# A change to a kernel

A Trainium2 kernel in raw Bass. Each change is traced through the code before it is run; then its result is given, and at the end why.

## The inputs

From the reference program:

~~~python
D_MODEL = 1024
BATCH = 1
SEQ = 512
DEPTH = 1
D_MIX = D_MODEL
M_HEADS = 4
M_HEAD_DIM = 128
D_MLSTM = M_HEADS * M_HEAD_DIM
D_GMLP = D_MIX - D_MLSTM
G_GROUPS = 4
G_DIM = D_GMLP // G_GROUPS
CHUNK = 128
CONV_K = 4
N_EXPERTS = 32
TOP_K = 4
D_FF = D_MODEL
SWIGLU_LIMIT = 7.0
SWIGLU_ALPHA = 1.702
MOE_BLOCK = 128
EPS = 1e-6
PROJ_SIZES = (D_MLSTM, D_MLSTM, D_MLSTM, D_MLSTM, M_HEADS, M_HEADS, D_GMLP, D_GMLP)
D_PROJ = sum(PROJ_SIZES)
kernel_name = "hybrid_mlstm_gmlp_moe"
_drawn_inputs = setup_inputs
def setup_inputs(seed: int = 0) -> dict:
    key = jax.random.key(seed)
    ks = jax.random.split(key, 24)
    nrm = lambda k, shape, s: jax.random.normal(k, shape, jnp.float32) * s
    L = DEPTH
    return {
        "x": nrm(ks[0], (BATCH, SEQ, D_MODEL), 1.0),
        "norm1_gain": 1.0 + nrm(ks[1], (L, D_MODEL), 0.05),
        "w_in": nrm(ks[2], (L, D_MODEL, D_PROJ), D_MODEL ** -0.5),
        "conv_qk": nrm(ks[3], (L, CONV_K, 2 * D_MLSTM), CONV_K ** -0.5),
        "b_igate": nrm(ks[4], (L, M_HEADS), 0.1),
        "b_fgate": jnp.linspace(3.0, 6.0, M_HEADS, dtype=jnp.float32)[None] + nrm(ks[5], (L, M_HEADS), 0.1),
        "mlstm_norm_gain": 1.0 + nrm(ks[6], (L, M_HEADS, M_HEAD_DIM), 0.05),
        "gmlp_ln_gain": 1.0 + nrm(ks[7], (L, D_GMLP), 0.05),
        "w_spatial": nrm(ks[8], (L, G_GROUPS, CHUNK, CHUNK), CHUNK ** -0.5),
        "b_spatial": 1.0 + nrm(ks[9], (L, G_GROUPS, CHUNK), 0.1),
        "gmlp_out_gain": 1.0 + nrm(ks[10], (L, D_GMLP), 0.05),
        "w_out": nrm(ks[11], (L, D_MIX, D_MODEL), D_MIX ** -0.5),
        "norm2_gain": 1.0 + nrm(ks[12], (L, D_MODEL), 0.05),
        "w_router": nrm(ks[13], (L, D_MODEL, N_EXPERTS), D_MODEL ** -0.5),
        "b_router": nrm(ks[14], (L, N_EXPERTS), 0.01),
        "w_up": nrm(ks[15], (L, N_EXPERTS, D_MODEL, 2 * D_FF), D_MODEL ** -0.5),
        "b_up": nrm(ks[16], (L, N_EXPERTS, 2 * D_FF), 0.02),
        "w_down": nrm(ks[17], (L, N_EXPERTS, D_FF, D_MODEL), D_FF ** -0.5),
        "b_down": nrm(ks[18], (L, N_EXPERTS, D_MODEL), 0.02),
        "final_gain": 1.0 + nrm(ks[19], (D_MODEL,), 0.05),
    }
def setup_inputs(seed=0):
    import zlib
    import numpy as np
    out = dict(_drawn_inputs(seed))
    spreads = {}
    factors = {'b_igate': 64.0, 'b_up': 6.246, 'b_down': 7.218}
    for name, (base, spread) in spreads.items():
        noise = np.random.default_rng([zlib.crc32(name.encode()), seed]).standard_normal(out[name].shape)
        drawn = base * np.exp(spread * noise) if base else spread * noise
        out[name] = __import__('jax').numpy.asarray(drawn.astype(out[name].dtype))
    for name, factor in factors.items():
        out[name] = (out[name] * factor).astype(out[name].dtype)
    return out
~~~

## The kernel

This version passes the check below. Parts that the changes do not touch are left out, as marked.

~~~python
import concourse.bass as bass
from concourse import mybir
from contextlib import ExitStack
f32 = mybir.dt.float32
f16 = mybir.dt.float16
i32 = mybir.dt.int32
u32 = mybir.dt.uint32
ALU = mybir.AluOpType
ACT = mybir.ActivationFunctionType
AXX = mybir.AxisListType.X
P = 128
T = 512
D = 1024
NT = T // P
NK = D // P
H = 4
HD = 128
DH = H * HD
NE = 32
TOPK = 4
BT = 32
NBMAX = T * TOPK // BT + NE
NROW = (T + BT) * H
YROW = (T * TOPK + BT) * H
QC = D // H
# ... lines 26 to 29 left out
def hybrid_layer(nc, x, norm1_gain, w_in, conv_qk, b_igate, b_fgate, mlstm_norm_gain, gmlp_ln_gain,
# ... lines 31 to 33 left out
    with ctx:
        def sb(name, shape, dt=f32):
            return ctx.enter_context(nc.sbuf_tensor(name, shape, dt))
        def sem(name):
            return ctx.enter_context(nc.semaphore(name))
# ... lines 39 to 44 left out
        W = [sb("W0", [P, WSZ]), sb("W1", [P, WSZ])]
# ... lines 46 to 51 left out
        ident = sb("ident", [P, P])
        n2g = sb("n2g", [P, NK])
        idx_tab = sb("idx_tab", [P, NBMAX], u32)
        gate_tab = sb("gate_tab", [P, NBMAX + 1])
        order_tab = sb("order_tab", [P, NE], i32)
        base_tab = sb("base_tab", [P, NE + 3], i32)
        idx_g = sb("idx_g", [P, 1], u32)
# ... lines 59 to 65 left out
        xg, xT, ysb = m(QC), m(QC), m(QC)
# ... lines 67 to 86 left out
        st = m(64)
        R = W[1]
# ... lines 89 to 100 left out
        G = R[:, 18456:24576]
# ... lines 102 to 108 left out
        n2row = [G[:, 2040:2552], G[:, 4620:5132]]
# ... lines 110 to 123 left out
        S = W[0][:, 2 * UPH:3 * UPH]
        xres = S[:, 0:4096].rearrange("p (c n) -> p c n", c=NT)
# ... lines 126 to 134 left out
        def r(n):
            off[0] += n
            return R[:, off[0] - n:off[0]]
# ... lines 138 to 140 left out
        gate = r(16).rearrange("p (c k) -> p c k", c=NT)
        gsum = r(4)
        grec = r(4)
        OH = r(512).rearrange("p (c k e) -> p c k e", c=NT, k=TOPK)
        OHD = r(512).rearrange("p (c k e) -> p c k e", c=NT, k=TOPK)
        Mk = r(128).rearrange("p (c e) -> p c e", c=NT)
        pos = r(128).rearrange("p (c e) -> p c e", c=NT)
        iota_i = r(96).bitcast(i32)
        iota_f = r(96)
        tokm_i = r(16).bitcast(i32)
        tokm = r(16)
        part_i = r(4).bitcast(i32)
        partf = r(4)
        ones = r(128)
        stri = r(128)
        tre = r(36)
        cnt = r(8)
        cnt_i = cnt.bitcast(i32)
        nbb = r(128 + NE)
# ... lines 160 to 169 stand in the diff
        lo16, hi16 = r(8).bitcast(f16), r(8).bitcast(f16)
        U16 = r(256).bitcast(f16).rearrange("p (a t) -> p a t", a=16)
        UT16 = r(256).bitcast(f16).rearrange("p (a t) -> p a t", a=16)
        G16 = r(768).bitcast(f16).rearrange("p (a g) -> p a g", a=16)
        Ug = r(512).rearrange("p (a t) -> p a t", a=16)
        tok_s, gate_s = r(48).bitcast(f16)[0:BT, :], r(96)[0:BT, :]
# ... lines 176 to 193 stand in the diff
        s_grp = sems("s_grp", 6)
        s_wo, s_xres = sem("s_wo"), sem("s_xres")
        s_const, s_gpart, s_gparte = sem("s_const"), sem("s_gpart"), sem("s_gparte")
        s_xsq, s_xs, s_xT, s_xTe = sem("s_xsq"), sem("s_xs"), sem("s_xT"), sem("s_xTe")
# ... lines 198 to 210 left out
        s_hT, s_hTe, s_out, s_h, s_h2, s_hs = (sem("s_hT"), sem("s_hTe"), sem("s_out"), sem("s_h"), sem("s_h2"),
                                              sem("s_hs"))
        s_nT, s_nTe, s_lg, s_lge = sem("s_nT"), sem("s_nTe"), sem("s_lg"), sem("s_lge")
# ... lines 214 to 226 stand in the diff
        m_u = sems("m_u", 4)
        m_z, m_gl, m_sg, m_lc, m_t, m_act, m_aT = (sem(n) for n in ("m_z", "m_gl", "m_sg", "m_lc", "m_t", "m_act",
                                                                   "m_aT"))
        m_yh = sem("m_yh")
        m_y, m_yb, m_ys, m_sc, m_is, m_ig = sem("m_y"), sem("m_yb"), sem("m_ys"), sem("m_sc"), sem("m_is"), sem("m_ig")
# ... lines 232 to 237 left out
            def link(ins):
                n[0] += 1
                ins.then_inc(ch[name], 1)
                eng.wait_ge(ch[name], n[0])
# ... lines 242 to 252 left out
        def load_bias_up(eng, par, e):
            src = b_up[0, e].rearrange("e (a j c) -> (e j) a c", j=H, c=128)
            eng.dma_start(bias_up[par][0:P:BT, :].rearrange("p (a c) -> p a c", c=128), src).then_inc(s_bu[par], 16)
        def load_bias_dn(eng, par, e):
            src = b_down[0, e].rearrange("e (j c) -> (e j) c", j=H)
            eng.dma_start(bias_dn[par][0:P:BT, :], src).then_inc(s_bd[par], 16)
        block = ctx.enter_context(nc.Block())
        @block.sync
        def _(sp):
# ... lines 262 to 277 left out
            sp.dma_start(yrow[0:T * TOPK * H, :].rearrange("(p r) (a n) -> p (r a) n", p=P, n=128),
                         yzero.unsqueeze(1).broadcast_to([P, T * TOPK * H * 2 // P, 128])).then_inc(s_yclear, 16)
            sp.wait_ge(s_proj, 24)
            for c in range(NT):
                sp.dma_start(xres[:, c, :], x[0, P * c:P * (c + 1), :]).then_inc(s_xres, 16)
            def first(par, n):
                load_piece(sp, par, n, slice(par, par + 1))
            first(0, 0)
            first(0, 1)
# ... lines 287 to 289 left out
            for n in range(2):
                sp.dma_start(n2row[n], norm2_gain[:, 512 * n:512 * (n + 1)].broadcast_to([P, 512])).then_inc(s_n2row, 16)
            first(1, 1)
            first(1, 4)
            sp.wait_ge(s_hTe, 2 * NT)
# ... lines 295 to 311 stand in the diff
            first(1, 3)
            with sp.Fori(1, NE // 2) as i:
                for par in range(2):
                    e = bass.ts(sp.value_load(order_tab[0:1, bass.ts(2 * i + par, 1)], min_val=0, max_val=NE - 1), 1)
                    done = sp.value_load(base_tab[0:1, bass.ts(2 * i + (par - 1), 1)], min_val=1, max_val=NBMAX - 1)
                    for n in range(6):
                        sp.wait_ge((*m_u, m_yh, m_y)[n], done)
# ... lines 319 to 330 left out
            done = sp.value_load(base_tab[0:1, NE - 1:NE], min_val=NE - 1, max_val=NBMAX - 2)
            plain = sp.value_load(base_tab[0:1, NE - 2:NE - 1], min_val=NE - 2, max_val=NBMAX - 3)
            sp.wait_ge(m_u[3], done)
# ... lines 334 to 336 left out
            for c in range(NT):
                rows = slice(P * H * TOPK * c, P * H * TOPK * (c + 1))
                sp.dma_start(yfin[:, c, :], yrow[rows, :].rearrange("(p r) n -> p (r n)", r=H * TOPK))\
# ... lines 340 to 342 left out
            sp.dma_start(grow, final_gain.rearrange("(a n) -> a n", a=1).broadcast_to([P, D])).then_inc(s_late, 16)
            sp.wait_ge(f_ready, 1)
            for c in range(NT):
                rows = slice(P * H * c, P * H * (c + 1))
# ... lines 347 to 352 left out
        def _(pool):
# ... lines 354 to 376 left out
            pool.affine_select(out=wspT.rearrange("p (g t) -> p g t", g=H), in_=wspT.rearrange("p (g t) -> p g t", g=H),
                               compare_op=ALU.is_ge, fill=0.0, base=0,
                               pattern=[[0, H], [1, P]], channel_multiplier=-1).then_inc(s_wspm, 1)
            def heads(c):
                pool.wait_ge(s_lsq, H * (c + 1))
                rstd(st[:, 24:28], HD, s_lr)
            def gate_in(c):
                pool.wait_ge(s_vsq, c + 1)
                rstd(st[:, 16 + c:17 + c], DH, s_vr)
            def gate_out(c):
                pool.wait_ge(s_hsq, c + 1)
                rstd(st[:, 20 + c:21 + c], DH, s_hsr)
# ... lines 389 to 394 left out
            pool.memset(misc[:, BIAS0:BIAS0 + 2 * (512 + QC)], 0.0).then_inc(s_bz, 1)
            pool.iota(iota_i, pattern=[[1, NBMAX]], base=0, channel_multiplier=0).then_inc(s_rc, 1)
            pool.iota(tokm_i, pattern=[[TOPK * P, NT], [1, TOPK]], base=-TOPK * T, channel_multiplier=TOPK)\
                .then_inc(s_rc, 1)
            pool.iota(part_i[:, 0:1], pattern=[[0, 1]], base=0, channel_multiplier=1).then_inc(s_rc, 1)
            pool.memset(ones, 1.0).then_inc(s_rc, 1)
            pool.memset(ones16, 1.0).then_inc(s_rc, 1)
            pool.memset(zrow, 0.0).then_inc(s_rc, 1)
            link(pool.memset(stri, 1.0))
            link(pool.affine_select(out=stri, in_=stri, compare_op=ALU.is_gt, fill=0.0, base=0,
                                    pattern=[[1, P]], channel_multiplier=-1))
            pool.tensor_copy(stri16, stri).then_inc(s_rc, 1)
            link(pool.memset(tre, 1.0))
            pool.affine_select(out=tre, in_=tre, compare_op=ALU.is_gt, fill=0.0, base=0,
                               pattern=[[1, 36]], channel_multiplier=-1).then_inc(s_rc, 1)
            pool.wait_ge(s_rc, 8)
            pool.dma_start(hsrow[T * H:NROW, :], zrow).then_inc(s_trash, 16)
            for c in range(NT):
                pool.wait_ge(s_h2, c + 1)
                rstd(st[:, 40 + c:41 + c], D, s_hr)
# ... lines 415 to 424 stand in the diff
                    .then_inc(m_xg, 16)
            def scatter(g):
                pool.tensor_copy(idx_s[:], idx_y[:, bass.ts(g, 1)]).then_inc(m_is, 1)
# ... lines 428 to 430 left out
                pool.indirect_dma_start(out=yrow, out_offset=bass.IndirectOffsetOnAxis(ap=idx_s[:, 0:1], axis=0),
                                        in_=ysb, in_offset=None).then_inc(m_sc, 16)
            def scatter_add(g):
                pool.tensor_copy(idx_s[:], idx_tab[:, bass.ts(g, 1)]).then_inc(m_is, 1)
                pool.wait_ge(m_is, g + 1)
                pool.wait_ge(m_ys, g + 1)
# ... lines 437 to 448 stand in the diff
            gather(3)
            pool.wait_ge(s_ytab, 1)
            pool.wait_ge(s_yclear, 16)
            scatter(0)
            with pool.Fori(4, add_from + 3) as g:
                pool.wait_ge(m_xT, g)
                pool.nop(nofuse=True)
                gather(g)
# ... lines 457 to 459 left out
            with pool.If_lt(pool.to_reg(add_from + 2), pool.to_reg(total)):
                with pool.Fori(add_from + 3, total + 1) as g:
                    pool.wait_ge(m_xT, g)
                    pool.nop(nofuse=True)
                    gather(g)
# ... lines 465 to 467 left out
            for back in (2, 1):
                g = pool.value_load(base_tab[0:1, NE + back:NE + back + 1], min_val=NE - back, max_val=NBMAX - 1 - back)
                pool.wait_ge(m_sc, 16 * g)
                pool.nop(nofuse=True)
# ... lines 472 to 478 stand in the diff
                pool.wait_ge(f_sq, c + 1)
                rstd(st_f[:, c:c + 1], D, f_r)
        @block.scalar
        def _(act):
# ... lines 483 to 489 left out
            for c in range(NT):
                act.wait_ge(s_tile[c], 16)
                act.activation(qkT[:, 2 * c:2 * c + 2, :], xin[:, c, :].rearrange("p (a n) -> p a n", a=2), ACT.Square,
                               accum_out=st[:, c:c + 1]).then_inc(s_xsq, 1)
            act.dma_start(bg[:, 0:4], b_igate.broadcast_to([P, H])).then_inc(s_gb, 16)
            act.dma_start(bg[:, 4:8], b_fgate.broadcast_to([P, H])).then_inc(s_gb, 16)
            act.dma_start(lng, gmlp_ln_gain.broadcast_to([P, DH])).then_inc(s_small, 16)
            act.dma_start(rb, b_router.broadcast_to([P, NE])).then_inc(s_small, 16)
# ... lines 498 to 534 left out
            def squares_vg(c):
                act.wait_ge(s_vnm, c + 1)
                after_squares()
                act.activation(vsqj, vg[:, c, :], ACT.Square, bias=st[:, 12 + c:13 + c],
                               accum_out=st[:, 16 + c:17 + c]).then_inc(s_vsq, 1)
                squares[0] = (s_vsq, c + 1)
            def squares_gating(c):
                act.wait_ge(s_hg, c + 1)
                after_squares()
                act.activation(vsqj, hcat[:, c, DH:D], ACT.Square, accum_out=st[:, 20 + c:21 + c]).then_inc(s_hsq, 1)
# ... lines 545 to 553 left out
            def squares_heads(c):
                act.wait_ge(s_xc, c + 1)
                after_squares()
                for h in range(H):
                    act.activation(vsqj[:, HD * h:HD * (h + 1)], hcat[:, c, HD * h:HD * (h + 1)], ACT.Square,
                                   accum_out=st[:, 24 + h:25 + h]).then_inc(s_lsq, 1)
                squares[0] = (s_lsq, H * (c + 1))
            def squares_h(c):
# ... lines 562 to 564 left out
                act.activation(sq1k, xres[:, c, :], ACT.Square, accum_out=st[:, 40 + c:41 + c]).then_inc(s_h2, 1)
                act.wait_ge(s_hr, c + 1)
                act.wait_ge(s_hpre, 2 * c + 2)
                act.activation(HS[:, c % 2, :], HS[:, c % 2, :], ACT.Copy, scale=st[:, 40 + c:41 + c]).then_inc(s_hs, 1)
                act.wait_ge(s_hs, c + 1)
                rows = slice(P * H * c, P * H * (c + 1))
                act.dma_start(hsrow[rows, :].rearrange("(p j) n -> p (j n)", j=H), HS[:, c % 2, :])\
                    .then_inc(s_rowst[c % 2], 16)
                act.dma_start(hres[rows, :].rearrange("(p j) n -> p (j n)", j=H), xres[:, c, :]).then_inc(s_hst, 16)
# ... lines 574 to 588 left out
            act.activation(gate, gate, ACT.Exp).then_inc(s_ex, 1)
            act.wait_ge(s_ug, 1)
            act.activation(G32, G16, ACT.Copy).then_inc(s_g32, 1)
            act.wait_ge(s_tab, 1)
            total = act.value_load(base_tab[0:1, NE:NE + 1], min_val=NE, max_val=NBMAX - 1)
# ... lines 594 to 602 left out
        def _(dve):
# ... lines 604 to 607 left out
            def x_norm(c):
                dve.wait_ge(s_xr, c + 1)
                V.tensor_scalar(xin[:, c, :], xin[:, c, :], st[:, c:c + 1], None, ALU.mult).then_inc(s_xs, 1)
# ... lines 611 to 634 left out
            V.scalar_tensor_tensor(lf.rearrange("p (c h) -> p c h", c=NT), gf[:, :, 4:8], 0.0, gtmp,
                                   ALU.min, ALU.subtract).then_inc(s_lf, 1)
# ... lines 637 to 652 left out
            def gates_rows():
# ... lines 654 to 677 left out
                V.tensor_tensor(Qq[3], negM, bT, ALU.subtract).then_inc(s_q, 1)
# ... lines 679 to 694 left out
            def vg_mean(c):
                dve.wait_ge(s_pev, 17 + 2 * c)
                V.tensor_scalar(st[:, 12 + c:13 + c], st[:, 8 + c:9 + c], -1.0 / DH, None, ALU.mult).then_inc(s_vnm, 1)
# ... lines 698 to 725 left out
            def numerators(c):
                if c >= 1:
                    dve.wait_ge(s_hm, c)
                for h in range(H):
# ... lines 730 to 734 left out
                    else:
# ... lines 736 to 739 left out
                        V.tensor_tensor(ND[:, h, :], ND[:, h, :], b[:, 0:129], ALU.add).then_inc(s_nd, 1)
                dve.wait_ge(s_nd, H * (c + 1))
            def heads_norm(c):
# ... lines 743 to 750 left out
                V.tensor_tensor(hc, hc, neg.unsqueeze(2).broadcast_to([P, H, HD]), ALU.add).then_inc(s_xc, 1)
# ... lines 752 to 765 left out
            def residual(c, n):
# ... lines 767 to 770 left out
                V.tensor_tensor(xres[:, c, s], B[n][:], xres[:, c, s], ALU.add).then_inc(s_h, 1)
# ... lines 772 to 775 left out
            def second_gain(c, n):
                if n == 0:
                    if c >= 2:
                        dve.wait_ge(s_rowst[c % 2], 16)
# ... lines 780 to 785 left out
                ins.then_inc(s_hpre, 1)
# ... lines 787 to 792 left out
            def top_experts(c):
# ... lines 794 to 801 left out
                link(V.tensor_tensor(OH[:, c], iota_f[:, 0:NE].unsqueeze(1).broadcast_to([P, TOPK, NE]),
                                     idxf[:, c, :].unsqueeze(2).broadcast_to([P, TOPK, NE]), ALU.is_equal))
                link(V.tensor_reduce(Mk[:, c, :], OH[:, c].rearrange("p k e -> p e k"), AXX, ALU.add))
                V.tensor_copy(Mk16[:, c, :], Mk[:, c, :]).then_inc(s_mk, 1)
# ... lines 806 to 818 left out
            for c in range(NT):
# ... lines 820 to 830 left out
                if c == 0:
                    dve.wait_ge(s_rc, 8)
                    V.tensor_copy(iota_f, iota_i)
                    V.tensor_copy(iota16, iota_i)
                    V.tensor_copy(tokm, tokm_i)
                    V.tensor_copy(spread16, ident[0:BT, 0:BT].unsqueeze(1).broadcast_to([BT, H, BT]))
                    V.tensor_copy(spread, ident[0:BT, 0:BT].unsqueeze(1).broadcast_to([BT, H, BT]))
                    V.tensor_scalar(part_i[:, 1:2], part_i[:, 0:1], 5, None, ALU.logical_shift_right)
                    link(V.tensor_scalar(part_i[:, 2:3], part_i[:, 0:1], 31, None, ALU.bitwise_and))
                    link(V.tensor_copy(partf[:, 1:3], part_i[:, 1:3]))
# ... lines 841 to 901 stand in the diff
            V.tensor_scalar(base_tab[:, NE + 2:NE + 3], B[7][:, NE:NE + 1], -2.0, None, ALU.add)
            link(V.tensor_copy(order_tab[:], B[7][:, 64:64 + NE]))
            dve.wait_ge(s_spread, 1)
            V.tensor_scalar(rowf, B[4][:, 0:NBMAX], 0.0, partf[:, 2:3], ALU.is_equal, ALU.mult)
            link(V.tensor_scalar(tok_i, B[4][:, 0:NBMAX], float(T * TOPK), None, ALU.add))
            link(V.tensor_scalar(tok_i, tok_i, 2, 2, ALU.logical_shift_right, ALU.logical_shift_left))
# ... lines 908 to 919 stand in the diff
                dve.wait_ge(s_spread, 2)
                V.tensor_copy(gate_tab[:, 1:NBMAX + 1], B[6][:, 0:NBMAX]).then_inc(s_gtab, 1)
                dve.wait_ge(s_gtab, 1)
            def block_front(g, par, lead):
                glu, lin = z[:, 0:256], z[:, 256:512]
                if lead:
                    dve.wait_ge(m_aT, g)
                dve.wait_ge(m_u[3], g + 1)
                V.tensor_tensor(z, B[0][:], bias_up[par], ALU.add).then_inc(m_z, 1)
# ... lines 929 to 932 left out
                V.scalar_tensor_tensor(lin, lin, 1.0, glu, ALU.add, ALU.mult).then_inc(m_t, 1)
                dve.wait_ge(m_t, g + 1)
                dve.wait_ge(m_sg, g + 1)
# ... lines 936 to 942 stand in the diff
                V.tensor_tensor(ysb, B[5][:, 0:QC], bias_dn[par], ALU.add).then_inc(m_yb, 1)
                dve.wait_ge(m_yb, g + 1)
                V.tensor_scalar(ysb, ysb, gate_tab[:, bass.ts(g, 1)], None, ALU.mult).then_inc(m_ys, 1)
            def act_turn(g, lead):
                if lead:
                    dve.wait_ge(m_y, g)
# ... lines 949 to 955 stand in the diff
            def expert(par, i, first, last):
                dve.wait_ge(s_bu[par], 16 * i + 16)
                dve.nop(nofuse=True)
                V.stream_shuffle(bias_up[par], bias_up[par], [0] * BT).then_inc(s_buc, 1)
                dve.wait_ge(s_buc, 2 * i + (par + 1))
                dve.nop(nofuse=True)
                lead = not isinstance(first, int)
                block_front(first, par, lead)
                act_turn(first, lead)
                if lead:
                    block_out(first, 1 - par)
                else:
                    gates_done()
                dve.wait_ge(s_bd[par], 16 * i + 16)
                dve.nop(nofuse=True)
                V.stream_shuffle(bias_dn[par], bias_dn[par], [0] * BT).then_inc(s_bdc, 1)
                dve.wait_ge(s_bdc, 2 * i + (par + 1))
                dve.nop(nofuse=True)
                with dve.If_lt(dve.to_reg(first + 1), dve.to_reg(last)):
                    with dve.Fori(first + 1, last) as g:
                        block_front(g, par, True)
                        act_turn(g, True)
                        block_out(g, par)
            def base(e):
                return dve.value_load(base_tab[0:1, bass.ts(e, 1)], min_val=1, max_val=NBMAX - 1)
            expert(0, 0, 0, base(1))
            expert(1, 0, base(1), base(2))
            with dve.Fori(1, NE // 2) as i:
                for par in range(2):
                    expert(par, i, base(2 * i + par), base(2 * i + par + 1))
            block_out(dve.value_load(base_tab[0:1, NE:NE + 1], min_val=NE, max_val=NBMAX - 1), 1)
            def sums(c):
                dve.wait_ge(f_rows[c], 32)
                link(V.tensor_tensor(yfin[:, c, 0:2 * D], yfin[:, c, 0:2 * D], yfin[:, c, 2 * D:4 * D], ALU.add))
                link(V.tensor_tensor(yfin[:, c, 0:D], yfin[:, c, 0:D], yfin[:, c, D:2 * D], ALU.add))
            def add_residual(c):
                dve.wait_ge(s_tile[c], 32)
                V.tensor_tensor(hfin[:, c, :], hfin[:, c, :], yfin[:, c, 0:D], ALU.add).then_inc(f_sum, 1)
# ... lines 994 to 1006 left out
        def _(pe):
            mm = nc.tensor.matmul
# ... lines 1009 to 1019 left out
            nc.tensor.transpose(B[5][:, 0:60], rows_src, ident[0:60, 0:60]).then_inc(s_rT, 1)
# ... lines 1021 to 1041 left out
            for f in range(8):
# ... lines 1043 to 1049 left out
                if f == 1:
                    pe.wait_ge(s_lf, 1)
                    pe.wait_ge(s_const, 6)
                    mm(B[5][:, 0:16], tri, lf, start=True, stop=True).then_inc(s_btok, 1)
# ... lines 1054 to 1059 left out
                if f == 6:
                    pe.wait_ge(s_q, 1)
                    picks = ident[:].rearrange("p (q n) -> p q n", q=4)[:, :, 0:H]
# ... lines 1063 to 1131 left out
            def router(c):
                if c >= 1:
                    pe.wait_ge(s_nTe, 2 * c)
                for hf in range(2):
                    pe.wait_ge(s_h, 2 * c + hf + 1)
                    for k in range(4):
                        ins = nc.tensor.transpose(B[4 + hf][:, P * k:P * (k + 1)],
                                                  xres[:, c, P * (4 * hf + k):P * (4 * hf + k + 1)], ident[:])
# ... lines 1140 to 1142 left out
                for k in range(NK):
                    if k % 4 == 0:
                        pe.wait_ge(s_nTe, 2 * c + k // 4 + 1)
                    ins = mm(B[6][:, 0:NE], hnT[:, c % 2, k, :], wr[:, k, :], start=(k == 0), stop=(k == NK - 1))
# ... lines 1147 to 1152 left out
            for c in range(NT):
# ... lines 1154 to 1161 left out
                elif c == 2:
# ... lines 1163 to 1166 left out
            pe.wait_ge(s_wo, 16)
            for c in range(NT):
                project_out(c)
            router(NT - 1)
# ... lines 1171 to 1192 stand in the diff
                ins.then_inc(s_tabs, 1)
            def spread_table(n, sp, small, bank):
# ... lines 1195 to 1211 stand in the diff
                    pe.wait_ge(m_z, g)
                for k in range(NK):
                    if loaded is not None and k % 2 == 0:
                        pe.wait_ge(s_w[par][k // 2], loaded)
                        pe.nop(nofuse=True)
                    for j in range(H):
                        ins = mm(B[0][BT * j:BT * (j + 1), :].rearrange("p (g h c) -> p g h c", g=2, h=2),
                                 xT[:, BT * k:BT * (k + 1)], up(par)[:, k, :, :, P * j:P * (j + 1)],
# ... lines 1220 to 1225 stand in the diff
                for q in range(NK):
                    if loaded is not None and q % 4 == 0:
                        pe.wait_ge(s_w[par][4 + q // 4], loaded)
                        pe.nop(nofuse=True)
                    for j in range(H):
                        ins = mm(B[5][BT * j:BT * (j + 1), 0:QC], aT[:, BT * q:BT * (q + 1)],
                                 down(par)[:, q, QC * j:QC * (j + 1)], start=(q == 0), stop=(q == NK - 1))
                    if q % 4 == 3:
                        ins.then_inc(m_yh if q == 3 else m_y, 1)
            def expert(par, i, first, last):
                lead = not isinstance(first, int)
                block_up(first, par, lead, 16 * i + 16)
# ... lines 1238 to 1252 stand in the diff
                    expert(par, i, base(2 * i + par), base(2 * i + par + 1))
            total = pe.value_load(base_tab[0:1, NE:NE + 1], min_val=NE, max_val=NBMAX - 1)
            block_down(total, 1, 16 * (NE // 2))
# ... lines 1256 to 1258 left out
_OUTS = [((1, T, D), "float32")]
# ... lines 1260 to 1276 left out
~~~

## The check

Each version is built for the chip and then run in the instruction-level simulator with its race detector on. The run must end, and the outputs must be finite and agree with the reference within bounds. A version can fail by a data race, a semaphore race, a deadlock, NaN or inf, wrong values, a read of memory that it has not written, or a refusal by the build. The simulator fills memory that was never written with NaN and refuses most reads of bytes that still belong to an earlier tile.

## Change 1, to the kernel above

~~~diff
--- before.py
+++ after.py
@@ -160,10 +160,10 @@
         bbs = r(36)
         expb = r(128)
         late = r(4)
-        before = r(36)
+        before, heavier, turnb, turn = r(36), r(32), r(32), r(4)
         behind, atp = r(36), r(36)
         dest = r(16)
-        lo, hi = r(16), r(16)
+        lo, hi, hi_r = r(16), r(16), r(16)
         Mk16 = r(64).bitcast(f16).rearrange("p (c e) -> p c e", c=NT)
         ones16, stri16 = r(64).bitcast(f16), r(64).bitcast(f16)
         iota16 = r(48).bitcast(f16)
@@ -176,18 +176,16 @@
         spread16 = r(64).bitcast(f16)[0:BT, :].rearrange("p (j t) -> p j t", j=H)
         spread = r(128)[0:BT, :].rearrange("p (j t) -> p j t", j=H)
         G32 = R[:, 14360:15896].rearrange("p (a g) -> p a g", a=16)
-        rk0 = r(4)
-        F0 = r(128).rearrange("p (c t) -> p c t", c=NT)
-        F16 = r(256).bitcast(f16).rearrange("p (c j t) -> p c j t", c=NT, j=H)
-        trash0 = r(4)
+        gain_q = R[:, 15896:16152]
+        rk = R[:, 16152:16176]
+        pick = [R[:, 16176:16304].rearrange("p (c t) -> p c t", c=NT), r(128).rearrange("p (c t) -> p c t", c=NT)]
         rowf = r(96)
         tok_i = r(96).bitcast(i32)
         zrow = r(256)
         assert off[0] <= 14336
         B = [ctx.enter_context(nc.psum_tensor(f"B{i}", [P, 512], f32)) for i in range(8)]
         s_tile = sems("s_tile", NT)
-        s_late_e, s_before, s_place, s_atp, s_order = (sem("s_late_e"), sem("s_before"), sem("s_place"), sem("s_atp"),
-                                                       sem("s_order"))
+        s_place, s_atp, s_order = sem("s_place"), sem("s_atp"), sem("s_order")
         s_gb, s_gtab, s_small_tab, s_spread, s_g32 = (sem("s_gb"), sem("s_gtab"), sem("s_small_tab"), sem("s_spread"),
                                                       sem("s_g32"))
         s_rows, s_wg, s_small, s_late = sem("s_rows"), sem("s_wg"), sem("s_small"), sem("s_late")
@@ -214,13 +212,14 @@
         s_rowst = sems("s_rowst", 2)
         s_trash = sem("s_trash")
         s_rc, s_v8, s_ex = sem("s_rc"), sem("s_v8"), sem("s_ex")
-        s_mk, s_cnt, s_nbb, s_bb, s_ug, s_tabs, s_tab = (sem("s_mk"), sem("s_cnt"), sem("s_nbb"), sem("s_bb"),
-                                                                sem("s_ug"), sem("s_tabs"), sem("s_tab"))
+        s_mk, s_cnt, s_bb, s_ug, s_tabs, s_tab = (sem("s_mk"), sem("s_cnt"), sem("s_bb"), sem("s_ug"), sem("s_tabs"),
+                                                  sem("s_tab"))
         s_w = [sems(f"s_w{par}_", 6) for par in range(2)]
+        s_ranked, s_rank = sem("s_ranked"), sem("s_rank")
         s_yclear = sem("s_yclear")
         f_rows = s_grp[0:NT]
         s_n2row, s_ytab = sem("s_n2row"), sem("s_ytab")
-        s_hpre, s_f16, s_fidx, s_hst = sem("s_hpre"), sem("s_f16"), sem("s_fidx"), sem("s_hst")
+        s_hpre, s_hst, s_pick, s_picked = sem("s_hpre"), sem("s_hst"), sem("s_pick"), sem("s_picked")
         s_bu, s_bd = sems("s_bu", 2), sems("s_bd", 2)
         s_bz, s_buc, s_bdc = sem("s_bz"), sem("s_buc"), sem("s_bdc")
         m_xg, m_xT = sem("m_xg"), sem("m_xT")
@@ -295,17 +294,19 @@
             first(0, 5)
             sp.wait_ge(s_out, 2 * NT)
             first(0, 2)
+            first(0, 3)
             sp.wait_ge(s_bz, 1)
             for par in range(2):
                 load_bias_up(sp, par, slice(par, par + 1))
                 load_bias_dn(sp, par, slice(par, par + 1))
-            first(0, 3)
-            sp.wait_ge(m_xg, 16)
-            sp.wait_ge(s_hst, 16 * NT)
-            first(0, 4)
-            first(1, 0)
             sp.wait_ge(s_lge, NT)
             first(1, 5)
+            for c in range(2):
+                sp.wait_ge(s_rowst[c], 16 * (NT // 2))
+            first(1, 0)
+            sp.wait_ge(s_hst, 16 * NT)
+            sp.wait_ge(s_picked, 2)
+            first(0, 4)
             sp.wait_ge(s_gtab, 1)
             sp.wait_ge(s_trash, 16)
             first(1, 2)
@@ -415,10 +416,12 @@
             for c in range(2):
                 pool.wait_ge(s_rowst[c], 16 * (NT // 2))
             pool.wait_ge(s_trash, 16)
+            pool.wait_ge(s_tab, 1)
+            total = pool.value_load(base_tab[0:1, NE:NE + 1], min_val=NE, max_val=NBMAX - 1)
+            add_from = pool.value_load(base_tab[0:1, NE - 2:NE - 1], min_val=NE - 2, max_val=NBMAX - 3)
             def gather(g):
-                if not isinstance(g, int) or g > 0:
-                    pool.tensor_copy(idx_g[:], idx_tab[:, bass.ts(g, 1)]).then_inc(m_ig, 1)
-                pool.wait_ge(m_ig, g + 1)
+                pool.tensor_copy(idx_g[:], idx_tab[:, bass.ts(g, 1)]).then_inc(m_ig, 1)
+                pool.wait_ge(m_ig, g - 1)
                 pool.nop(nofuse=True)
                 pool.indirect_dma_start(out=xg, out_offset=None, in_=hsrow,
                                         in_offset=bass.IndirectOffsetOnAxis(ap=idx_g[:, 0:1], axis=0))\
@@ -437,12 +440,6 @@
                 pool.nop(nofuse=True)
                 pool.indirect_dma_start(out=hres, out_offset=bass.IndirectOffsetOnAxis(ap=idx_s[:, 0:1], axis=0),
                                         in_=ysb, in_offset=None, compute_op=ALU.add).then_inc(m_sc, 16)
-            gather(0)
-            pool.wait_ge(s_tab, 1)
-            total = pool.value_load(base_tab[0:1, NE:NE + 1], min_val=NE, max_val=NBMAX - 1)
-            add_from = pool.value_load(base_tab[0:1, NE - 2:NE - 1], min_val=NE - 2, max_val=NBMAX - 3)
-            pool.wait_ge(m_xT, 1)
-            gather(1)
             pool.wait_ge(m_xT, 2)
             gather(2)
             pool.wait_ge(m_xT, 3)
@@ -472,7 +469,7 @@
                 scatter_add(g)
             pool.wait_ge(m_sc, 16 * total)
             pool.nop(nofuse=True)
-            pool.wait_ge(m_xg, 16 * total + 16)
+            pool.wait_ge(m_xg, 16 * g)
             pool.nop(nofuse=True)
             pool.memset(idx_s[:], 0).then_inc(f_ready, 1)
             for c in range(NT):
@@ -841,61 +838,90 @@
                     link(V.tensor_scalar(partf[:, 3:4], partf[:, 1:2], float(T * TOPK * H), None, ALU.add))
                     V.tensor_scalar(partf[:, 2:3], partf[:, 2:3], float(H), None, ALU.mult)
                     link(V.tensor_copy(partf[:, 0:1], part_i[:, 0:1]))
-                    V.tensor_scalar(late[:, 1:2], partf[:, 0:1], 1.5, None, ALU.is_gt)
+                    link(V.tensor_scalar(late[:, 1:2], partf[:, 0:1], 1.5, 4096.0, ALU.is_lt, ALU.mult))
+                    V.tensor_tensor(late[:, 1:2], late[:, 1:2], partf[:, 0:1], ALU.subtract)
                     link(V.tensor_scalar(expb, ones, partf[:, 0:1], None, ALU.mult))
-                    link(V.tensor_scalar(partf[:, 0:1], partf[:, 1:2], float(T * H), None, ALU.add))
+                    for j in range(H):
+                        q = slice(BT * j, BT * (j + 1))
+                        for n in range(2):
+                            V.tensor_copy(gain_q[q, P * n:P * (n + 1)].rearrange("p (m r i) -> p m r i", m=2, r=2),
+                                          n2row[n][q, :].rearrange("p (m j i r) -> p j m r i", m=2, j=H, r=2)[:, j])
             top_experts(NT - 1)
             V.tensor_tensor(gate, v8[:, :, 0:TOPK], v8[:, :, 0:1].broadcast_to([P, NT, TOPK]), ALU.subtract)\
                 .then_inc(s_v8, 1)
             dve.wait_ge(s_cnt, 1)
-            ranks0 = B[2][:, 0:NT * NE].rearrange("p (c e) -> p c e", c=NT)[:, :, 0]
-            link(V.scalar_tensor_tensor(rk0, ranks0, 1.0, Mk[:, :, 0], ALU.add, ALU.mult))
-            link(V.tensor_tensor(F0, iota_f[:, 1:BT + 1].unsqueeze(1).broadcast_to([P, NT, BT]),
-                                 rk0.unsqueeze(2).broadcast_to([P, NT, BT]), ALU.is_equal))
-            V.tensor_tensor(F16, F0.unsqueeze(2).broadcast_to([P, NT, H, BT]),
-                            tokm.rearrange("p (c k) -> p c k", c=NT)[:, :, 0:1].unsqueeze(3)
-                            .broadcast_to([P, NT, H, BT]), ALU.mult).then_inc(s_f16, 1)
-            link(V.tensor_scalar(cnt_i[0:NE, 1:2], B[0][0:NE, 0:1], float(BT - 1), None, ALU.add))
+            ranks = B[2][:, 0:NT * NE].rearrange("p (c e) -> p c e", c=NT)
+            lanes = iota_f[:, 1:BT + 1].unsqueeze(1).broadcast_to([P, NT, BT])
+            roots = st[:, 40:44].unsqueeze(2).broadcast_to([P, NT, BT])
+            def picks(n, place):
+                link(V.tensor_tensor(pick[n], lanes, place.unsqueeze(2).broadcast_to([P, NT, BT]), ALU.is_equal))
+                V.tensor_tensor(pick[n], pick[n], roots, ALU.mult).then_inc(s_pick, 1)
+            link(V.scalar_tensor_tensor(rk[:, 0:4], ranks[:, :, 0], 1.0, Mk[:, :, 0], ALU.add, ALU.mult))
+            picks(0, rk[:, 0:4])
+            V.tensor_scalar(rk[:, 16:17], B[1][:, 96:97], BT + 0.5, None, ALU.is_gt)
+            link(V.tensor_scalar(cnt_i[0:NE, 1:2], B[1][0:NE, 64:65], float(BT - 1), None, ALU.add))
             link(V.tensor_scalar(cnt_i[0:NE, 2:3], cnt_i[0:NE, 1:2], 5, None, ALU.logical_shift_right))
             link(V.tensor_scalar(cnt[0:NE, 4:5], cnt_i[0:NE, 2:3], 1.0, None, ALU.max))
-            link(V.tensor_scalar(late[0:NE, 0:1], cnt[0:NE, 4:5], 1.0, late[0:NE, 1:2], ALU.is_equal, ALU.mult))
-            V.tensor_scalar(nbb[0:NE, P:P + NE], ones[0:NE, 0:NE], late[0:NE, 0:1], None, ALU.mult).then_inc(s_nbb, 1)
+            link(V.tensor_scalar(late[0:NE, 0:1], cnt[0:NE, 4:5], float(NE), late[0:NE, 1:2], ALU.mult, ALU.add))
+            V.tensor_scalar(nbb[0:NE, P:P + NE], ones[0:NE, 0:NE], late[0:NE, 0:1], None, ALU.mult).then_inc(s_ranked, 1)
             link(V.tensor_scalar(nbb[0:NE, 0:P], ones[0:NE, :], cnt[0:NE, 4:5], None, ALU.mult))
-            dve.wait_ge(s_fidx, 1)
-            link(V.tensor_scalar(trash0[:, 0:1], B[7][:, 0:1], 0.0, partf[:, 2:3], ALU.is_equal, ALU.mult))
-            V.scalar_tensor_tensor(idx_g[:], B[7][:, 0:1], partf[:, 0:1], trash0[:, 0:1], ALU.add, ALU.add)\
-                .then_inc(m_ig, 1)
-            dve.wait_ge(s_late_e, 1)
-            link(V.scalar_tensor_tensor(before[0:NE, 0:NE], B[5][0:NE, 0:NE], late[0:NE, 0:1], tre[0:NE, 0:NE],
-                                        ALU.subtract, ALU.add))
-            V.tensor_scalar(before[0:NE, 0:NE], before[0:NE, 0:NE], 0.0, 1.0, ALU.max, ALU.min).then_inc(s_before, 1)
+            dve.wait_ge(s_picked, 1)
+            link(V.tensor_tensor(xg, B[3][:, 0:QC], gain_q, ALU.mult))
+            V.transpose(xT, xg).then_inc(m_xT, 1)
+            dve.wait_ge(s_rank, 1)
+            V.tensor_scalar(heavier[0:NE, 0:NE], B[5][0:NE, 0:NE], late[0:NE, 0:1], None, ALU.is_lt).then_inc(s_ranked, 1)
+            link(V.tensor_tensor(OHD, OH, ranks.unsqueeze(2).broadcast_to([P, NT, TOPK, NE]), ALU.mult))
+            dve.wait_ge(s_rank, 2)
+            rank = B[5][0:NE, 64:65]
+            V.tensor_scalar(turn[0:NE, 0:1], rank, 2.0, -1.0, ALU.mult, ALU.add)
+            V.tensor_scalar(turn[0:NE, 1:2], rank, -2.0, 2.0 * NE - 2.0, ALU.mult, ALU.add)
+            link(V.tensor_scalar(turn[0:NE, 2:3], rank, NE - 1.5, 2.0 * NE, ALU.is_gt, ALU.mult))
+            link(V.scalar_tensor_tensor(turn[0:NE, 3:4], turn[0:NE, 0:1], turn[0:NE, 1:2], turn[0:NE, 2:3],
+                                        ALU.min, ALU.add))
+            V.tensor_scalar(turnb[0:NE, 0:NE], ones[0:NE, 0:NE], turn[0:NE, 3:4], None, ALU.mult).then_inc(s_ranked, 1)
+            link(V.tensor_reduce(dest, OHD, AXX, ALU.add))
+            dve.wait_ge(s_rank, 3)
+            V.tensor_scalar(before[0:NE, 0:NE], B[5][0:NE, 128:128 + NE], turn[0:NE, 3:4], None, ALU.is_gt)\
+                .then_inc(s_ranked, 1)
+            link(V.scalar_tensor_tensor(rk[:, 4:8], ranks[:, :, 1], 1.0, Mk[:, :, 1], ALU.add, ALU.mult))
+            link(V.scalar_tensor_tensor(rk[:, 8:12], rk[:, 0:4], -float(BT), rk[:, 4:8], ALU.add, ALU.subtract))
+            link(V.scalar_tensor_tensor(rk[:, 12:16], rk[:, 8:12], rk[:, 16:17], rk[:, 4:8], ALU.mult, ALU.add))
+            picks(1, rk[:, 12:16])
+            desti, hii = lo.bitcast(i32), hi.bitcast(i32)
+            link(V.tensor_copy(desti, dest))
+            link(V.tensor_scalar(hii, desti, 5, None, ALU.logical_shift_right))
+            link(V.tensor_scalar(desti, desti, 31, None, ALU.bitwise_and))
+            V.tensor_copy(hi_r, hii)
+            link(V.tensor_copy(lo16, desti))
             dve.wait_ge(s_bb, 1)
             link(V.tensor_copy(bbs[:, 0:NE], B[1][:, 0:NE]))
-            link(V.scalar_tensor_tensor(pos, bbs[:, 0:NE].unsqueeze(1).broadcast_to([P, NT, NE]), float(BT),
-                                        B[2][:, 0:128].rearrange("p (c e) -> p c e", c=NT), ALU.mult, ALU.add))
-            link(V.tensor_tensor(OHD, OH, pos.unsqueeze(2).broadcast_to([P, NT, TOPK, NE]), ALU.mult))
+            link(V.tensor_tensor(OHD, OH, bbs[:, 0:NE].unsqueeze(1).unsqueeze(1).broadcast_to([P, NT, TOPK, NE]),
+                                 ALU.mult))
             link(V.tensor_reduce(dest, OHD, AXX, ALU.add))
-            desti = lo.bitcast(i32)
-            link(V.tensor_copy(desti, dest))
-            hii = hi.bitcast(i32)
-            link(V.tensor_scalar(hii, desti, 5, None, ALU.logical_shift_right))
-            link(V.tensor_scalar(desti, desti, 31, None, ALU.bitwise_and))
-            V.tensor_copy(hi16, hii)
-            link(V.tensor_copy(lo16, desti))
+            link(V.tensor_tensor(hi16, dest, hi_r, ALU.add))
             slots = iota16[:, 0:BT].unsqueeze(1).broadcast_to([P, 16, BT])
             blocks = iota16.unsqueeze(1).broadcast_to([P, 16, NBMAX])
             lo_b, hi_b = lo16.unsqueeze(2).broadcast_to([P, 16, BT]), hi16.unsqueeze(2).broadcast_to([P, 16, NBMAX])
+            V.tensor_tensor(G16, blocks, hi_b, ALU.is_equal).then_inc(s_ug, 1)
             link(V.tensor_tensor(U16, slots, lo_b, ALU.is_equal))
-            V.tensor_tensor(UT16, U16, tokm.unsqueeze(2).broadcast_to([P, NT * TOPK, BT]), ALU.mult)
-            V.tensor_tensor(G16, blocks, hi_b, ALU.is_equal).then_inc(s_ug, 1)
-            dve.wait_ge(m_xg, 16)
-            V.transpose(xT, xg).then_inc(m_xT, 1)
+            V.tensor_tensor(UT16, U16, tokm.unsqueeze(2).broadcast_to([P, NT * TOPK, BT]), ALU.mult).then_inc(s_ug, 1)
             dve.wait_ge(s_place, 1)
             link(V.tensor_copy(late[0:NE, 2:3], B[6][0:NE, 0:1]))
             V.tensor_scalar(behind[0:NE, 0:NE + 1], iota_f[0:NE, 0:NE + 1], late[0:NE, 2:3], None, ALU.is_gt)
             V.tensor_scalar(atp[0:NE, 0:NE], iota_f[0:NE, 0:NE], late[0:NE, 2:3], None, ALU.is_equal).then_inc(s_atp, 1)
+            dve.wait_ge(s_ex, 1)
+            link(V.tensor_reduce(gsum, gate, AXX, ALU.add))
+            link(V.reciprocal(grec, gsum))
+            link(V.tensor_tensor(gate, gate, grec.unsqueeze(2).broadcast_to([P, NT, TOPK]), ALU.mult))
+            V.tensor_tensor(Ug.rearrange("p (c k) t -> p c k t", c=NT), U16.rearrange("p (c k) t -> p c k t", c=NT),
+                            gate.unsqueeze(3).broadcast_to([P, NT, TOPK, BT]), ALU.mult).then_inc(s_ug, 1)
+            dve.wait_ge(s_picked, 2)
+            V.tensor_tensor(xg, B[3][:, QC:2 * QC], gain_q, ALU.mult).then_inc(s_pick, 1)
+            dve.wait_ge(s_pick, 3)
+            dve.wait_ge(m_u[3], 1)
+            V.transpose(xT, xg).then_inc(m_xT, 1)
             dve.wait_ge(s_tabs, 1)
-            V.tensor_copy(tok_s, B[3][0:BT, 0:NBMAX]).then_inc(s_small_tab, 1)
+            V.tensor_copy(tok_s, B[5][0:BT, 0:NBMAX]).then_inc(s_small_tab, 1)
             dve.wait_ge(s_order, 1)
             V.tensor_copy(base_tab[:, 0:NE + 1], B[7][:, 0:NE + 1])
             V.tensor_scalar(base_tab[:, NE + 1:NE + 2], B[7][:, NE:NE + 1], -1.0, None, ALU.add)
@@ -908,12 +934,6 @@
             V.scalar_tensor_tensor(idx_tab[:], tok_i, partf[:, 1:2], rowf, ALU.add, ALU.add).then_inc(s_tab, 1)
             link(V.tensor_scalar(rowf, rowf, partf[:, 3:4], None, ALU.add))
             V.scalar_tensor_tensor(idx_y, B[4][:, 0:NBMAX], float(H), rowf, ALU.mult, ALU.add).then_inc(s_ytab, 1)
-            dve.wait_ge(s_ex, 1)
-            link(V.tensor_reduce(gsum, gate, AXX, ALU.add))
-            link(V.reciprocal(grec, gsum))
-            link(V.tensor_tensor(gate, gate, grec.unsqueeze(2).broadcast_to([P, NT, TOPK]), ALU.mult))
-            V.tensor_tensor(Ug.rearrange("p (c k) t -> p c k t", c=NT), U16.rearrange("p (c k) t -> p c k t", c=NT),
-                            gate.unsqueeze(3).broadcast_to([P, NT, TOPK, BT]), ALU.mult).then_inc(s_ug, 1)
             def gates_done():
                 dve.wait_ge(s_tabs, 2)
                 V.tensor_copy(gate_s, B[7][0:BT, 0:NBMAX]).then_inc(s_small_tab, 1)
@@ -936,7 +956,8 @@
                 V.tensor_tensor(glu.rearrange("p (m r i) -> p m i r", m=2, r=4),
                                 lin.rearrange("p (m i r) -> p m i r", m=2, r=4),
                                 sg.rearrange("p (m i r) -> p m i r", m=2, r=4), ALU.mult).then_inc(m_act, 1)
-                x_turn(g + 1)
+                if lead:
+                    x_turn(g + 1)
             def block_out(g, par):
                 dve.wait_ge(m_y, g)
                 dve.wait_ge(m_is, g)
@@ -949,7 +970,7 @@
                 dve.wait_ge(m_act, g + 1)
                 V.transpose(aT, z[:, 0:256]).then_inc(m_aT, 1)
             def x_turn(g):
-                dve.wait_ge(m_xg, 16 * g + 16)
+                dve.wait_ge(m_xg, 16 * (g - 1))
                 V.transpose(xT, xg).then_inc(m_xT, 1)
             V.memset(ysb, 0.0).then_inc(m_yb, 1)
             dve.wait_ge(m_yb, 1)
@@ -1171,22 +1192,41 @@
             pe.wait_ge(s_rc, 8)
             pe.wait_ge(s_mk, NT)
             for c in range(NT):
-                mm(B[0][0:NE, 0:1], Mk16[:, c, :], ones16[:, 0:1], start=(c == 0), stop=(c == NT - 1))
-            for c in range(NT):
                 for d in range(c + 1):
-                    ins = mm(B[2][:, NE * c:NE * (c + 1)], stri16 if d == c else ones16, Mk16[:, d, :],
-                             start=(d == 0), stop=(d == c))
+                    mm(B[2][:, NE * c:NE * (c + 1)], stri16 if d == c else ones16, Mk16[:, d, :],
+                       start=(d == 0), stop=(d == c))
+            for c in range(NT):
+                mm(B[1][0:NE, 64:65], Mk16[:, c, :], ones16[:, 0:1], start=(c == 0), stop=(c == NT - 1))
+            for c in range(NT):
+                ins = mm(B[1][:, 96:97], ones16, Mk16[:, c, 0:1], start=(c == 0), stop=(c == NT - 1))
             ins.then_inc(s_cnt, 1)
-            pe.wait_ge(s_f16, 1)
-            for c in range(NT):
-                ins = mm(B[7][:, 0:1], F16[:, c].rearrange("p j t -> p (j t)"), ones16[:, 0:1],
-                         start=(c == 0), stop=(c == NT - 1))
-            ins.then_inc(s_fidx, 1)
-            pe.wait_ge(s_nbb, 1)
-            mm(B[5][0:NE, 0:NE], nbb[0:NE, P:P + NE], ident[0:NE, 0:NE], start=True, stop=True).then_inc(s_late_e, 1)
-            pe.wait_ge(s_before, 1)
-            mm(B[1][:, 0:NE], nbb[0:NE, 0:P], before[0:NE, 0:NE], start=True, stop=True).then_inc(s_bb, 1)
-            mm(B[6][0:NE, 0:1], before[0:NE, 0:NE], ones[0:NE, 0:1], start=True, stop=True).then_inc(s_place, 1)
+            def pick_rows(n):
+                pe.wait_ge(s_pick, n + 1)
+                for c in range(NT):
+                    quarters = xres[:, c, :].rearrange("p (m j i r) -> p j m r i", m=4, j=H, r=2)
+                    for j in range(H):
+                        ins = mm(B[3][BT * j:BT * (j + 1), QC * n:QC * (n + 1)]
+                                 .rearrange("p (m r i) -> p m r i", m=4, r=2), pick[n][:, c, :], quarters[:, j],
+                                 start=(c == 0), stop=(c == NT - 1))
+                ins.then_inc(s_picked, 1)
+            def late_rows():
+                pe.wait_ge(s_ranked, 1)
+                mm(B[5][0:NE, 0:NE], nbb[0:NE, P:P + NE], ident[0:NE, 0:NE], start=True, stop=True).then_inc(s_rank, 1)
+            def place_ranks():
+                pe.wait_ge(s_ranked, 2)
+                mm(B[5][0:NE, 64:65], heavier[0:NE, 0:NE], ones[0:NE, 0:1], start=True, stop=True).then_inc(s_rank, 1)
+            def place_turns():
+                pe.wait_ge(s_ranked, 3)
+                mm(B[5][0:NE, 128:128 + NE], turnb[0:NE, 0:NE], ident[0:NE, 0:NE], start=True, stop=True)\
+                    .then_inc(s_rank, 1)
+            def bases():
+                pe.wait_ge(s_ranked, 4)
+                mm(B[1][:, 0:NE], nbb[0:NE, 0:P], before[0:NE, 0:NE], start=True, stop=True).then_inc(s_bb, 1)
+                mm(B[6][0:NE, 0:1], before[0:NE, 0:NE], ones[0:NE, 0:1], start=True, stop=True).then_inc(s_place, 1)
+            def order():
+                pe.wait_ge(s_atp, 1)
+                mm(B[7][:, 0:NE + 1], nbb[0:NE, 0:P], behind[0:NE, 0:NE + 1], start=True, stop=True)
+                mm(B[7][:, 64:64 + NE], expb[0:NE, :], atp[0:NE, 0:NE], start=True, stop=True).then_inc(s_order, 1)
             def table(U, G, bank):
                 for a in range(NT * TOPK):
                     ins = mm(B[bank][0:BT, 0:NBMAX], U[:, a, :], G[:, a, :], start=(a == 0), stop=(a == NT * TOPK - 1))
@@ -1195,17 +1235,17 @@
                 pe.wait_ge(s_small_tab, n)
                 mm(B[bank][:, 0:NBMAX], sp.rearrange("p j t -> p (j t)"), small, start=True, stop=True)\
                     .then_inc(s_spread, 1)
-            pe.wait_ge(s_ug, 1)
-            table(UT16, G16, 3)
-            pe.wait_ge(s_atp, 1)
-            mm(B[7][:, 0:NE + 1], nbb[0:NE, 0:P], behind[0:NE, 0:NE + 1], start=True, stop=True)
-            mm(B[7][:, 64:64 + NE], expb[0:NE, :], atp[0:NE, 0:NE], start=True, stop=True).then_inc(s_order, 1)
-            spread_table(1, spread16, tok_s, 4)
-            def gates():
-                pe.wait_ge(s_ug, 2)
-                pe.wait_ge(s_g32, 1)
-                table(Ug, G32, 7)
-                spread_table(2, spread, gate_s, 6)
+            def between(k):
+                if k == 0:
+                    place_ranks()
+                elif k == 1:
+                    place_turns()
+                elif k == 2:
+                    bases()
+                elif k == 4:
+                    pick_rows(1)
+            pick_rows(0)
+            late_rows()
             def block_up(g, par, before, loaded):
                 pe.wait_ge(m_xT, g + 1)
                 if before:
@@ -1220,6 +1260,8 @@
                                  start=(k == 0), stop=(k == NK - 1))
                     if k % 2 == 1:
                         ins.then_inc(m_u[k // 2], 1)
+                    if not before:
+                        between(k)
             def block_down(g, par, loaded):
                 pe.wait_ge(m_aT, g)
                 pe.wait_ge(m_yb, g)
@@ -1238,15 +1280,25 @@
                 if lead:
                     block_down(first, 1 - par, 16 * i + 16 * par)
                 else:
-                    gates()
+                    tables()
+                    last = base(1)
                 with pe.If_lt(pe.to_reg(first + 1), pe.to_reg(last)):
                     with pe.Fori(first + 1, last) as g:
                         block_up(g, par, True, None)
                         block_down(g, par, 16 * i + 16)
             def base(e):
                 return pe.value_load(base_tab[0:1, bass.ts(e, 1)], min_val=1, max_val=NBMAX - 1)
-            pe.wait_ge(s_tab, 1)
-            expert(0, 0, 0, base(1))
+            def tables():
+                pe.wait_ge(s_ug, 2)
+                table(UT16, G16, 5)
+                order()
+                spread_table(1, spread16, tok_s, 4)
+                pe.wait_ge(s_ug, 3)
+                pe.wait_ge(s_g32, 1)
+                table(Ug, G32, 7)
+                spread_table(2, spread, gate_s, 6)
+                pe.wait_ge(s_tab, 1)
+            expert(0, 0, 0, None)
             expert(1, 0, base(1), base(2))
             with pe.Fori(1, NE // 2) as i:
                 for par in range(2):
~~~

### Trace

1. Hunks in order.
- Scratch: `heavier, turnb, turn`, `hi_r`, `gain_q`, `rk`, `pick` added; `rk0`, `F0`, `F16`, `trash0` removed.
- Semaphores: `s_ranked`, `s_rank`, `s_pick`, `s_picked` added; `s_nbb`, `s_late_e`, `s_before`, `s_f16`, `s_fidx` removed.
- SP: order of `first(0, 3)`, `first(1, 5)`, `first(1, 0)`, `first(0, 4)`; the last now waits on `s_picked`.
- Pool: gathers 0 and 1 removed, `m_ig` and `m_xg` counts shifted, `s_tab` waited earlier.
- DVE: `gain_q` built; blocks 0 and 1 taken from `B[3]`; ranking by block count; gate normalisation and `Ug` moved ahead of the `B[7]` reads; `s_ug` now reaches 3.
- DVE front: `x_turn` only if `lead`, with a new count.
- PE: counts into `B[1]`, `pick_rows` into `B[3]`, ranking through `B[5]`, `between(k)` inside the first `block_up`, all tables moved into `tables()`.

2. Scratch. Additions through `r()` are 32+32+4, 16 and 128, which is 212 columns; removals are 4+128+256+4, which is 392. The assert on 14336 still holds. Outside `r()`, `G32` ends at 15896, `gain_q` at 16152, `rk` at 16176 and `pick[0]` at 16304: disjoint. Earlier tenants of columns 15896 to 16304 are in left-out lines.

3. Gather counts. `gather(2)` is the first, so after gather g `m_ig` is g-1 and `m_xg` is 16(g-1). `x_turn(2)` waits 16, which is one gather. Gathers run to `total`, giving 16(total-1). The closing wait is `16 * g` with `g` last loaded from `base_tab[NE+1]`, which is total-1. The counts agree.

4. `m_xT`. Block 0's transpose gives 1. The second transpose gives 2, after `dve.wait_ge(m_u[3], 1)`, so block 0's matmuls have finished with `xT`. `block_front(0)` has `lead` false and skips `x_turn`; block 1's front gives 3. `gather(2)` waits `m_xT` 2 before overwriting `xg`. Closed.

5. Can the first `block_up` deadlock? PE runs `pick_rows(0)` (needs `s_pick` 1), then `late_rows` (`s_ranked` 1), then waits `m_xT` 1. DVE issues all three without needing `s_rank`. At k=0 PE needs `s_ranked` 2, given after `s_rank` 1; at k=1 it needs 3, after `s_rank` 2; at k=2 it needs 4, after `s_rank` 3; at k=4 it needs `s_pick` 2. DVE reaches `m_u[3]` only after all of these. SP loads pieces 0 to 3 of `W[0]` before its `s_picked` 2 wait. No cycle.

6. Layout of picked rows. `pick_rows` places feature m·256+j·64+i·2+r at partition 32j+t, column 64m+32r+i. `gain_q` uses m=2 within each half n, the same map. After the 32×32 transpose, chunk k=2m+r, partition p holds feature 256m+2p+r. Rows and gain agree. Outputs start at partitions 0, 32, 64 and 96 with 32 columns of weights, which the array takes.

7. `xres` shares the down part of `W[0]`. `first(0, 4)` waits `s_hst` 64 and `s_picked` 2, so both picks have read it. Closed. `roots` reads `st[:, 40:44]`; the DVE wait for `s_hr` is not among the printed lines.

8. `B[5]` chain. `late_rows` writes columns 0:32; `heavier` reads them and raises `s_ranked` to 2; `place_ranks` waits for that. The same hand-over holds for columns 64 and 128. The table into `B[5]` waits `s_ug` 2, later on DVE than the `before` instruction. Closed. `B[1]` column 96 and column 64 are read before `s_ranked` 1, ahead of `bases`. Closed.

9. Rank order. `late` is 32·blocks + 4096·(p<1.5) − p. Experts 0 and 1 both get 4096, so which has rank 0? If expert 1 has more blocks than expert 0, its value exceeds expert 0's by at least 31, and expert 1 takes rank 0 and turn −1. But `first(0, n)` put expert 0's weights in `W[0]`, and `pick[0]` takes expert 0's tokens. The tables would then disagree with the first blocks. This depends on the drawn counts, so it is a possible wrong-value fault, not a certain one.

10. `B[7]` in `tables()`. PE runs, in order:
`table(UT16, G16, 5)`;
`order()`, which writes `B[7][:, 0:33]` and `B[7][:, 64:96]` and raises `s_order`;
`spread_table(1, spread16, tok_s, 4)`, which waits `s_small_tab` 1;
`pe.wait_ge(s_ug, 3)`, `pe.wait_ge(s_g32, 1)`;
`table(Ug, G32, 7)`, which writes `B[7][0:32, 0:96]`.
The DVE readers of `order()`'s result are `V.tensor_copy(base_tab[:, 0:NE + 1], B[7][:, 0:NE + 1])`, two `tensor_scalar` reads of `B[7][:, NE:NE + 1]`, and `V.tensor_copy(order_tab[:], B[7][:, 64:64 + NE])`, all after `dve.wait_ge(s_order, 1)`.
Question: does any of PE's waits follow those reads?

11. `s_small_tab` 1 comes from the `tok_s` copy, placed before `dve.wait_ge(s_order, 1)`; it says nothing of the `B[7]` reads. `s_ug` 3 comes from the `Ug` product, now before `dve.wait_ge(s_tabs, 1)`, so earlier still. `s_g32` follows `s_ug` 1 on ScalarE. `pe.wait_ge(s_tab, 1)`, which does follow the reads, stands at the end of `tables()`, after the overwrite. `table` itself contains no wait. So nothing orders the reads of `B[7]` before the next write.

12. In the version before, `Ug` and its `s_ug` 2 followed `idx_y`, hence followed every `B[7]` read, and PE also waited `s_tab` before expert 0. Moving the gate block up removed the first, and moving the wait removed the second.

13. Timing. After `s_order` DVE has several PSUM reads with a `link` among them. PE needs only one spread matmul before the sixteen matmuls into `B[7]`, all of whose waits are already met or nearly so. The Trainium skill's PSUM page says the chip does not arbitrate a TensorE write against a VectorE read in one bank and quadrant, and calls for a semaphore guard by bank. The byte ranges overlap as well: columns 0:96 on partitions 0 to 31 cover `base_tab`'s and `order_tab`'s sources.

14. Remaining places. `B[6]` is rewritten only after `s_small_tab` 2, given after DVE's read for `late`. `B[4]` is written once by `spread_table(1)`. `B[3]` has its halves written before each `s_picked`; `pick_rows(1)` writes after `m_xT` 1, hence after DVE's first read. `last = base(1)` is loaded after `s_tab`. These hold.

15. Weighing. The unordered pair on `B[7]` exists on every schedule and would be met before any output is made; the tie between experts 0 and 1 depends on the drawn counts and would show only later. The forecast is a data race on `B[7]` between `table(Ug, G32, 7)` on TensorE and the `base_tab` and `order_tab` reads on VectorE.

Verdict before the run: it fails with a data race (chance of passing: 5 in 100).

### Result

The version failed with a data race.

~~~text
PsumBankConflict: PSUM bank conflict (core 0): PE WRITE(B7) and the earlier DVE READ(B7) both use PSUM bank 7, partitions 0-31, and nothing orders them: the earlier instruction is DVE instruction #370 and engine PE is only synchronized with DVE instructions through #366.
Prior Instruction I-1593 : DVE TensorCopy out=[dt.int32@order_tab_set:[[32, 128], [1, 32]]] in=[dt.float32@B7_set+64:[[512, 128], [1, 32]]]  update:S[chain_dve]++1
Current Instruction I-2859 :  PE Matmult wait:S[s_g32]>=1 out=[dt.float32@B7_set:[[512, 32], [1, 96]]] in=[dt.float32@W1_set+14360:[[24576, 128], [1, 96]], dt.float32@W1_set+12236:[[24576, 128], [1, 32]]] start_tensor_calc=True stop_tensor_calc=False tile_size=(128, 32) tile_position=(0, 0) 
~~~

## Trying a fix

Steps 10 and 11 found this: DVE #370 is the `order_tab` read of `B[7]`, and PE, known in step only through #366, starts `table(Ug, G32, 7)`. The `s_tab` wait must stand before that table; `s_tab` is raised after every read of `order()`'s result.

~~~diff
--- before.py
+++ after.py
@@ -1296,7 +1296,7 @@
                 pe.wait_ge(s_ug, 3)
                 pe.wait_ge(s_g32, 1)
+                pe.wait_ge(s_tab, 1)
                 table(Ug, G32, 7)
                 spread_table(2, spread, gate_s, 6)
-                pe.wait_ge(s_tab, 1)
             expert(0, 0, 0, None)
             expert(1, 0, base(1), base(2))
~~~

`idx_tab` raises `s_tab` after the last read of `order()`'s columns, and needs only `s_order` and `s_spread` 1, which PE has already issued, so the moved wait closes no cycle. `last = base(1)` stays behind it. No count or space changes. The remaining risk is what the race hid: step 9's order of experts 0 and 1, wrong if expert 1 has more blocks, and overlaps in left-out lines. Chance of passing: 77 in 100.

The patched version passed the check.

The pass confirms that the moved wait orders the reads of `B[7]` before the overwrite and that no later check fails; the patched version was not run on a chip. It cures the fault. It gives up the overlap of `table(Ug, G32, 7)` with the `tok_i` and `idx_tab` work. "must stand" is too strong: another wait that follows the `order_tab` read and needs nothing of this table would do. "needs only `s_order` and `s_spread` 1" omits earlier DVE waits such as `s_picked` 2 and `s_tabs` 1, likewise already served. Step 9's ranking is another place to mend.

## Why change 1 failed

The deciding rule is on the skill's PSUM page: a TensorE write and a VectorE read of one bank and quadrant must be ordered. In the kernel before, `Ug` raised `s_ug` after `idx_y`, and PE waited `s_tab` before `expert(0, 0, 0, base(1))`; either protected `B[7]`. A chip would be harmed too wherever the two meet, since it does not arbitrate, and the table could replace unread values.

The trace in hindsight. Steps 10 and 11 decided it, and both hold: every wait between `order()` and `table(Ug, G32, 7)` was traced to a point that does not follow the reads. Step 12 names both lost protections rightly.

Recounted: 212 columns added, 392 removed, total-1 gathers, sixteen table matmuls. Steps 2, 7 and 9 leave doubts open: step 2 over earlier tenants in left-out lines, step 7 over a DVE wait for `s_hr` that is not printed, step 9 over the drawn counts.

Step 9's doubt stays in the patched version, whose hunk leaves the ranking alone: more blocks for expert 1 than for expert 0 would put expert 1 first, though `first(0, 0)` loads expert 0. The pass shows only that the checked inputs do not trip it; other counts are not run. The pass also agrees with steps 3 to 6 and 8 in the simulator.

To carry over. When a producer is moved ahead of other reads on its engine, or a wait behind a write, list again for each reused PSUM bank which remaining wait of the writer follows the last read. A semaphore that used to imply those reads may no longer do so.
